# Reordered start of the kernel: AdaLN modulation columns computed with a broadcast silu operand into other PSUM banks, with the bias band, flip and lambda work moved after the first layer norm

A Trainium2 kernel in raw Bass, reviewed for correctness before it was run.

## The reference

~~~python
import math
import jax, jax.numpy as jnp
from jax import lax
import numpy as np
D_MODEL = 1024
BATCH = 1
SEQ = 1024
DEPTH = 1
CHUNK = 64
Q_BLOCK = 128
ATTN_WIDTH = D_MODEL // 2
POOL_WIDTH = D_MODEL - ATTN_WIDTH
DIFF_HEAD_DIM = 64
N_ATTN_HEADS = ATTN_WIDTH // (2 * DIFF_HEAD_DIM)
POOL_WINDOWS = (2, 4, 8, 16)
N_POOL_GROUPS = len(POOL_WINDOWS)
POOL_GROUP = POOL_WIDTH // N_POOL_GROUPS
IN_COLS = 3 * ATTN_WIDTH + POOL_WIDTH
N_BUCKETS = 32
MAX_DISTANCE = 128
N_EXPERTS = 32
TOP_K = 4
D_FF = D_MODEL
SWIGLU_LIMIT = 7.0
SWIGLU_ALPHA = 1.702
EXPERT_BLOCK = 128
DEEPNORM_ALPHA = (2.0 * DEPTH) ** 0.25
DEEPNORM_BETA = (8.0 * DEPTH) ** -0.25
LN_EPS = 1e-5
kernel_name = "hybrid_diffattn_pool_moe_deepnorm_adaln"
def layer_norm(x, g=None, b=None, eps=LN_EPS):
    xf = x.astype(jnp.float32)
    mu = jnp.mean(xf, axis=-1, keepdims=True)
    var = jnp.mean(jnp.square(xf - mu), axis=-1, keepdims=True)
    y = (xf - mu) * lax.rsqrt(var + eps)
    if g is not None:
        y = y * g.astype(jnp.float32) + b.astype(jnp.float32)
    return y.astype(x.dtype)
def rms_norm(x, g, eps=LN_EPS):
    xf = x.astype(jnp.float32)
    y = xf * lax.rsqrt(jnp.mean(jnp.square(xf), axis=-1, keepdims=True) + eps)
    return (y * g.astype(jnp.float32)).astype(x.dtype)
def modulate(h, shift, scale):
    return h * (1.0 + scale[:, None, :]) + shift[:, None, :]
def t5_bucket(rel):
    nb = N_BUCKETS // 2
    ret = (rel > 0).astype(jnp.int32) * nb
    n = jnp.abs(rel)
    max_exact = nb // 2
    nf = jnp.maximum(n, 1).astype(jnp.float32)
    large = max_exact + (jnp.log(nf / max_exact) / math.log(MAX_DISTANCE / max_exact)
                         * (nb - max_exact)).astype(jnp.int32)
    large = jnp.minimum(large, nb - 1)
    return ret + jnp.where(n < max_exact, n, large)
def diff_attention(q, k, v, lam, rel_bias):
    S = q.shape[1]
    scale = DIFF_HEAD_DIM ** -0.5
    neg = jnp.finfo(jnp.float32).min
    outs = []
    for i in range(S // Q_BLOCK):
        q0 = i * Q_BLOCK
        kend = q0 + Q_BLOCK
        qb = q[:, q0:kend]
        kb = k[:, :kend]
        vb = v[:, :kend]
        s = jnp.einsum('bqhmd,bkhmd->bhmqk', qb, kb).astype(jnp.float32) * scale
        qpos = q0 + jnp.arange(Q_BLOCK, dtype=jnp.int32)
        kpos = jnp.arange(kend, dtype=jnp.int32)
        bias = rel_bias.astype(jnp.float32)[t5_bucket(kpos[None, :] - qpos[:, None])]
        bias = jnp.transpose(bias, (2, 0, 1))
        mask = (kpos[None, :] // CHUNK) <= (qpos[:, None] // CHUNK)
        s = jnp.where(mask, s + bias[None, :, None], neg)
        p = jax.nn.softmax(s, axis=-1)
        a = p[:, :, 0] - lam * p[:, :, 1]
        outs.append(jnp.einsum('bhqk,bkhe->bqhe', a.astype(vb.dtype), vb))
    return jnp.concatenate(outs, axis=1)
def pool_mixer(u, w_pool, b_pool, pool_scale):
    B, S, C = u.shape
    uf = u.astype(jnp.float32)
    cs = jnp.concatenate([jnp.zeros((B, 1, C), jnp.float32), jnp.cumsum(uf, axis=1)], axis=1)
    t = jnp.arange(S, dtype=jnp.int32)
    groups = []
    for g, w in enumerate(POOL_WINDOWS):
        lo_c, hi_c = g * POOL_GROUP, (g + 1) * POOL_GROUP
        lo = jnp.maximum(t + 1 - w, 0)
        win_sum = cs[:, 1:, lo_c:hi_c] - cs[:, lo, lo_c:hi_c]
        cnt = jnp.minimum(t + 1, w).astype(jnp.float32)[None, :, None]
        groups.append(win_sum / cnt - uf[..., lo_c:hi_c])
    pooled = jnp.stack(groups, axis=2).astype(u.dtype)
    y = jnp.einsum('bsgc,gcd->bsgd', pooled, w_pool) + b_pool
    return y.reshape(B, S, C) * pool_scale
def moe_ffn(h, w_router, b_router, w_gate_up, b_gate_up, w_down, b_down):
    N, D = h.shape
    logits = (h @ w_router + b_router).astype(jnp.float32)
    top_v, top_i = lax.top_k(logits, TOP_K)
    gates = jax.nn.softmax(top_v, axis=-1)
    NK = N * TOP_K
    flat_e = top_i.reshape(-1).astype(jnp.int32)
    flat_tok = jnp.arange(NK, dtype=jnp.int32) // TOP_K
    flat_g = gates.reshape(-1)
    order = jnp.argsort(flat_e)
    sorted_e = flat_e[order]
    sorted_tok = flat_tok[order]
    sorted_g = flat_g[order]
    counts = jnp.bincount(flat_e, length=N_EXPERTS).astype(jnp.int32)
    padded = ((counts + EXPERT_BLOCK - 1) // EXPERT_BLOCK) * EXPERT_BLOCK
    pad_end = jnp.cumsum(padded)
    pad_start = pad_end - padded
    start = jnp.cumsum(counts) - counts
    rank = jnp.arange(NK, dtype=jnp.int32) - start[sorted_e]
    dest = pad_start[sorted_e] + rank
    n_blocks = -(-NK // EXPERT_BLOCK) + N_EXPERTS
    P = n_blocks * EXPERT_BLOCK
    row_tok = jnp.full((P,), N, jnp.int32).at[dest].set(sorted_tok)
    h_pad = jnp.concatenate([h, jnp.zeros((1, D), h.dtype)], axis=0)[row_tok]
    h_pad = h_pad.reshape(n_blocks, EXPERT_BLOCK, D)
    block_e = jnp.searchsorted(pad_end, jnp.arange(n_blocks, dtype=jnp.int32) * EXPERT_BLOCK, side='right')
    block_e = jnp.minimum(block_e, N_EXPERTS - 1).astype(jnp.int32)
    def expert_block(args):
        xb, e = args
        hgu = xb @ w_gate_up[e] + b_gate_up[e]
        gate = jnp.minimum(hgu[:, :D_FF], SWIGLU_LIMIT)
        up = jnp.clip(hgu[:, D_FF:], -SWIGLU_LIMIT, SWIGLU_LIMIT)
        act = (up + 1.0) * (gate * jax.nn.sigmoid(SWIGLU_ALPHA * gate))
        return act @ w_down[e] + b_down[e]
    y_pad = lax.map(expert_block, (h_pad, block_e)).reshape(P, D)
    y_sorted = y_pad[dest] * sorted_g[:, None].astype(y_pad.dtype)
    return jax.ops.segment_sum(y_sorted, sorted_tok, num_segments=N)
def setup_inputs(seed: int = 0) -> dict:
    key = jax.random.key(seed)
    ks = jax.random.split(key, 26)
    f32 = jnp.float32
    nrm = lambda k, shape, s: jax.random.normal(k, shape, f32) * s
    D, L, E, H = D_MODEL, DEPTH, N_EXPERTS, N_ATTN_HEADS
    return {
        "x": nrm(ks[0], (BATCH, SEQ, D), 1.0),
        "c": nrm(ks[1], (BATCH, D), 1.0),
        "w_ada": nrm(ks[2], (L, D, 6 * D), 0.5 * D ** -0.5),
        "b_ada": nrm(ks[3], (L, 6 * D), 0.01),
        "w_in": nrm(ks[4], (L, D, IN_COLS), D ** -0.5),
        "lambda_q1": nrm(ks[5], (L, DIFF_HEAD_DIM), 0.1),
        "lambda_k1": nrm(ks[6], (L, DIFF_HEAD_DIM), 0.1),
        "lambda_q2": nrm(ks[7], (L, DIFF_HEAD_DIM), 0.1),
        "lambda_k2": nrm(ks[8], (L, DIFF_HEAD_DIM), 0.1),
        "subln_g": 1.0 + nrm(ks[9], (L, 2 * DIFF_HEAD_DIM), 0.1),
        "rel_bias": nrm(ks[10], (N_BUCKETS, H), 0.5),
        "w_pool": nrm(ks[11], (L, N_POOL_GROUPS, POOL_GROUP, POOL_GROUP), POOL_GROUP ** -0.5),
        "b_pool": nrm(ks[12], (L, N_POOL_GROUPS, POOL_GROUP), 0.01),
        "pool_scale": 1.0 + nrm(ks[13], (L, POOL_WIDTH), 0.1),
        "w_out": nrm(ks[14], (L, D, D), D ** -0.5 * DEEPNORM_BETA),
        "ln1_g": 1.0 + nrm(ks[15], (L, D), 0.1),
        "ln1_b": nrm(ks[16], (L, D), 0.01),
        "w_router": nrm(ks[17], (L, D, E), D ** -0.5),
        "b_router": nrm(ks[18], (L, E), 0.01),
        "w_gate_up": nrm(ks[19], (L, E, D, 2 * D_FF), D ** -0.5),
        "b_gate_up": nrm(ks[20], (L, E, 2 * D_FF), 0.01),
        "w_down": nrm(ks[21], (L, E, D_FF, D), D_FF ** -0.5 * DEEPNORM_BETA),
        "b_down": nrm(ks[22], (L, E, D), 0.01),
        "ln2_g": 1.0 + nrm(ks[23], (L, D), 0.1),
        "ln2_b": nrm(ks[24], (L, D), 0.01),
    }
def reference(x, c, w_ada, b_ada, w_in, lambda_q1, lambda_k1, lambda_q2, lambda_k2, subln_g,
              rel_bias, w_pool, b_pool, pool_scale, w_out, ln1_g, ln1_b, w_router, b_router,
              w_gate_up, b_gate_up, w_down, b_down, ln2_g, ln2_b):
    B, S, D = x.shape
    A = ATTN_WIDTH
    cond = jax.nn.silu(c)
    for l in range(DEPTH):
        mod = cond @ w_ada[l] + b_ada[l]
        sh1, sc1, g1, sh2, sc2, g2 = jnp.split(mod, 6, axis=-1)
        h = modulate(layer_norm(x), sh1, sc1)
        proj = h @ w_in[l]
        q = proj[..., :A].reshape(B, S, N_ATTN_HEADS, 2, DIFF_HEAD_DIM)
        k = proj[..., A:2 * A].reshape(B, S, N_ATTN_HEADS, 2, DIFF_HEAD_DIM)
        v = proj[..., 2 * A:3 * A].reshape(B, S, N_ATTN_HEADS, 2 * DIFF_HEAD_DIM)
        u = proj[..., 3 * A:]
        lam_init = 0.8 - 0.6 * math.exp(-0.3 * l)
        lam = (jnp.exp(jnp.sum(lambda_q1[l].astype(jnp.float32) * lambda_k1[l].astype(jnp.float32)))
               - jnp.exp(jnp.sum(lambda_q2[l].astype(jnp.float32) * lambda_k2[l].astype(jnp.float32)))
               + lam_init)
        o = diff_attention(q, k, v, lam, rel_bias)
        o = rms_norm(o, subln_g[l]) * (1.0 - lam_init)
        p = pool_mixer(u, w_pool[l], b_pool[l], pool_scale[l])
        mix = jnp.concatenate([o.reshape(B, S, A), p], axis=-1) @ w_out[l]
        x = layer_norm(DEEPNORM_ALPHA * x + g1[:, None, :] * mix, ln1_g[l], ln1_b[l])
        h2 = modulate(layer_norm(x), sh2, sc2)
        y = moe_ffn(h2.reshape(B * S, D), w_router[l], b_router[l], w_gate_up[l], b_gate_up[l],
                    w_down[l], b_down[l]).reshape(B, S, D)
        x = layer_norm(DEEPNORM_ALPHA * x + g2[:, None, :] * y, ln2_g[l], ln2_b[l])
    return x
_drawn_inputs = setup_inputs
def setup_inputs(seed=0):
    import zlib
    import numpy as np
    out = dict(_drawn_inputs(seed))
    spreads = {}
    factors = {'b_ada': 6.403,
     'lambda_q1': 200.0,
     'lambda_k1': 8.0,
     'lambda_q2': 8.0,
     'lambda_k2': 8.0,
     'subln_g': 5.283,
     'rel_bias': 4.17,
     'b_pool': 8.0,
     'pool_scale': 5.219,
     'ln1_b': 4.928,
     'b_router': 25.421,
     'b_gate_up': 54.578,
     'b_down': 39.984,
     'ln2_b': 5.711}
    for name, (base, spread) in spreads.items():
        noise = np.random.default_rng([zlib.crc32(name.encode()), seed]).standard_normal(out[name].shape)
        drawn = base * np.exp(spread * noise) if base else spread * noise
        out[name] = __import__('jax').numpy.asarray(drawn.astype(out[name].dtype))
    for name, factor in factors.items():
        out[name] = (out[name] * factor).astype(out[name].dtype)
    return out
~~~

## The kernel before

This version passed the check below.

Parts that the change does not touch are left out, as marked.

~~~python
from contextlib import ExitStack
import concourse.bass as bass
from concourse import mybir
ALU = mybir.AluOpType
ACT = mybir.ActivationFunctionType
F32 = mybir.dt.float32
BF16 = mybir.dt.bfloat16
I32 = mybir.dt.int32
U32 = mybir.dt.uint32
AX = mybir.AxisListType.X
P = 128
D = 1024
S = 1024
KT = D // P
TT = S // P
HEADS = 4
HD = 64
WINDOWS = (2, 4, 8, 16)
PAD = max(WINDOWS)
E = 32
TOPK = 4
SLOTS = 1024
GROUP = 384
WIDTHS = tuple(range(P, GROUP + 1, 32))
MAX_GROUPS = 42
X_PER_BANK = {1: 4, 2: 2, 3: 1}
STEPS_HEAD = 56
GT = 48
CHUNK = 8 * 512
ALPHA = 2.0 ** 0.25
EPS = 1e-5
FIN_POOL = (1, 3, 5, 7)
LIMIT = 7.0
SIG = 1.702
LAM_INIT = 0.2
MASKED = -1.0e30
NEAR = 2 * P
REL = 3 * P
def build(nc, x, cols_in, rows_in, lnrows, rel_bias, bucket_hot, w_ada, w_head, w_u, w_pool,
          w_out, w_router, w_gu, w_dn, b_moe, out):
    bias_dram = nc.dram_tensor("bias_dram", [HEADS, REL], F32, kind="Internal").ap()
    h2_dram = nc.dram_tensor("h2_dram", [2 * S, D], F32, kind="Internal").ap()
    acc_dram = nc.dram_tensor("acc_dram", [2 * S, D], F32, kind="Internal").ap()
    slot_dram = nc.dram_tensor("slot_dram", [E * SLOTS + P, 2], I32, kind="Internal").ap()
    with ExitStack() as ctx:
        def sb(name, shape, dt=F32):
            return ctx.enter_context(nc.sbuf_tensor(name, shape, dt))
        def sem(name):
            return ctx.enter_context(nc.semaphore(name))
# ... lines 50 to 95 left out
        ps = ctx.enter_context(nc.psum_tensor("ps", [P, 8, 512], F32))
        def bank(b, n=1):
            return ps[:, b:b + n, :].rearrange("p b n -> p (b n)")
        X = xarea[:].rearrange("p (t d) -> p t d", t=TT)
        hT = harea[:].rearrange("p (k s) -> p k s", k=KT)
        whead = ring[:, 1, 0:KT * 384].rearrange("p (k n) -> p k n", k=KT)
        wu = ring[:, 0, :].rearrange("p (k n) -> p k n", k=KT)
        adac = [ring[:, i, :].rearrange("p (k n) -> p k n", k=KT) for i in range(4)]
        att = ring[:, 2:4, :].rearrange("p a n -> p (a n)")
        qT = att[:, 0:1024]
        kT = att[:, 1024:2048]
        vv = att[:, 2048:3072]
        pr = att[:, 3072:7168].rearrange("p (a m s) -> p a m s", a=2, m=2)
        aT = att[:, 7168:8192]
        mixT = ring[:, 4:6, :].rearrange("p a n -> p (a n)").rearrange("p (k s) -> p k s", k=KT)
        xh = mixT
        hot = ubuf[0:E, 0, 0:REL]
        brow = ubuf[0:HEADS, 1, 0:REL]
        nearup = ubuf[:, 2, 0:HEADS * NEAR]
        flip = near[:, 0, 0:P]
        silu_wide = ubuf[:].rearrange("p i n -> p (i n)")[:, 0:KT * P].rearrange("p (k m) -> p k m", k=KT)
        wout = [ring[:, i, :].rearrange("p (k n) -> p k n", k=KT) for i in range(2)]
        oall = rows[:, 0:4, :].rearrange("p a n -> p (a n)").rearrange("p (q h e) -> p q h e", q=TT, h=HEADS)
        tmp = ring[:, 2:4, :].rearrange("p a n -> p (a n)").rearrange("p (i d) -> p i d", i=8)
        r1, x1, ax, xn, h2 = (tmp[:, i, :] for i in range(5))
        h2T = tmp[:, 5, :].rearrange("p (k s) -> p k s", k=KT)
        hotk = rows[:, 0, :].rearrange("p (j e) -> p j e", e=E)
        logits = rows[:, 2, 0:TT * E].rearrange("p (t e) -> p t e", e=E)
        mask = rows[:, 2, TT * E:2 * TT * E].rearrange("p (t e) -> p t e", e=E)
        hotr = rows[:, 1, :].rearrange("p (j e) -> p j e", e=E)
        slotpat = near[:].rearrange("p h n -> p (h n)").bitcast(I32)
        xg = xarea[:, 0:3 * D].rearrange("p (b d) -> p b d", b=3)
        ysb = xarea[:, 3 * D:6 * D].rearrange("p (b d) -> p b d", b=3)
        xT = harea[:, 0:KT * GROUP].rearrange("p (k n) -> p k n", k=KT)
        actT = harea[:, KT * GROUP:2 * KT * GROUP].rearrange("p (k n) -> p k n", k=KT)
        yT = harea[:, 6144:6144 + 2 * GROUP].rearrange("p (i n) -> p i n", i=2)
        et = xarea[:, 6 * D:6 * D + 4 * GROUP].rearrange("p (i n) -> p i n", i=4)
        eg = et[:, 0:2, :]
# ... lines 134 to 141 left out
        small_loaded = sem("small_loaded")
        x_loaded = [sem(f"x_loaded{i}") for i in range(2)]
        ada_loaded = [sem(f"ada_loaded{i}") for i in range(4)]
        wu_loaded = sem("wu_loaded")
        head_loaded = sem("head_loaded")
# ... lines 147 to 152 left out
        sig_ready = sem("sig_ready")
        silu_ready = sem("silu_ready")
        brow_psum = sem("brow_psum")
        brow_ready = sem("brow_ready")
# ... lines 157 to 256 left out
        def _(sp):
            sp.dma_start(cols[:], cols_in).then_inc(cols_loaded, 16)
            for hf in range(2):
                sp.dma_start(X[:, 4 * hf:4 * hf + 4, :],
                             x[hf * 512:hf * 512 + 512, :].rearrange("(t p) d -> p t d", p=P)).then_inc(x_loaded[hf], 16)
            for i in range(4):
                sp.dma_start(ring[:, i, :], w_ada[i]).then_inc(ada_loaded[i], 16)
            sp.dma_start(relb[:], rel_bias).then_inc(small_loaded, 16)
            sp.dma_start(hot, bucket_hot).then_inc(small_loaded, 16)
# ... lines 266 to 269 left out
            sp.dma_start(bias_dram, brow).then_inc(brow_stored, 16)
            sp.wait_ge(ada_psum, 1)
            sp.dma_start(ring[:, 0, :], w_u).then_inc(wu_loaded, 16)
            sp.wait_ge(ada_psum, 2)
            sp.dma_start(ring[:, 1, 0:KT * 384], w_head[0]).then_inc(head_loaded, 16)
            sp.wait_ge(brow_stored, 16)
            band = bass.AP(bias_dram.tensor, 0, [[1, P], [REL, HEADS], [1, NEAR]])
            sp.dma_start(nearup.rearrange("p (h n) -> p h n", h=HEADS), band).then_inc(near_loaded, 16)
            with sp.Fori(1, HEADS) as h:
                sp.wait_ge(qkv_psum, 3 * h)
# ... lines 280 to 286 left out
            for i in range(2):
                sp.dma_start(ring[:, 2 + i % 2, :], w_ada[4 + i]).then_inc(ada_loaded[2 + i % 2], 16)
            sp.wait_ge(oT_psum, TT)
            sp.dma_start(rows[:], lnrows[0:5].partition_broadcast(P)).then_inc(rows_loaded, 16)
            for i in range(2, 8):
                sp.wait_ge(row_psum, i - 1)
                sp.dma_start(ring[:, 2 + i % 2, :], w_ada[4 + i]).then_inc(ada_loaded[2 + i % 2], 16)
            sp.wait_ge(zero_ready, 1)
            sp.dma_start(slot_dram[0:E * SLOTS, :].rearrange("(p a) c -> p (a c)", p=P), slotpat[:, 0:512]).then_inc(slots_cleared, 16)
# ... lines 296 to 332 left out
        def _(pool):
# ... lines 334 to 347 left out
            pool.affine_select(out=tri[:], in_=tri[:], compare_op=ALU.is_gt, fill=0.0, base=0,
                               pattern=[[1, P]], channel_multiplier=-1).then_inc(consts, 1)
            pool.iota(iote[:, 0, :], [[1, E]], base=0, channel_multiplier=0, allow_small_or_imprecise_dtypes=True).then_inc(consts, 1)
            pool.iota(iote[:, 1, :], [[SLOTS, E]], base=0, channel_multiplier=0, allow_small_or_imprecise_dtypes=True).then_inc(consts, 1)
            pool.iota(cnt16[:, 0, :], [[1, PAD]], base=1, channel_multiplier=0, allow_small_or_imprecise_dtypes=True).then_inc(consts, 1)
            pool.iota(tokid[:], [[P, TT]], base=0, channel_multiplier=1).then_inc(consts, 1)
            pool.iota(iog[:], [[1, GT]], base=0, channel_multiplier=0, allow_small_or_imprecise_dtypes=True).then_inc(consts, 1)
            pool.wait_ge(on_ready, 1)
            pool.iota(slotpat[:, 512:768], [[1, 256]], base=0, channel_multiplier=256).then_inc(pat_step, 1)
# ... lines 357 to 367 left out
            for j in range(TT * TOPK):
                pool.indirect_dma_start(out=slot_dram, out_offset=bass.IndirectOffsetOnAxis(ap=desti[:, j:j + 1], axis=0),
                                        in_=entry[:, j // TOPK, j % TOPK, :], in_offset=None,
                                        bounds_check=E * SLOTS - 1, oob_is_err=True).then_inc(slots_written, 16)
            pool.wait_ge(slots_written, 16 * TT * TOPK)
            pool.wait_ge(pads_stored, 16 * 8)
# ... lines 374 to 378 left out
            def gather(n, blocks, row, total):
# ... lines 380 to 384 left out
                for b in range(blocks):
                    pool.indirect_dma_start(out=xg[:, b, :], out_offset=None, in_=h2_dram,
                                            in_offset=bass.IndirectOffsetOnAxis(ap=code_in[:, b, 0:1], axis=0),
                                            bounds_check=2 * S - 1, oob_is_err=True).then_inc(gathered, 16)
                pool.wait_ge(gathered, 16 * total)
                pool.sem_inc(x_here, 1)
# ... lines 391 to 401 left out
            with pool.Fori(0, MAX_GROUPS) as g:
                w = pool.value_load(gtab[0:1, bass.ds(g, 1)], min_val=0, max_val=4 * GROUP + 3)
                with pool.If(w > 0):
# ... lines 405 to 420 left out
                    for blocks in (1, 2, 3):
                        with pool.If(nb == blocks):
                            pool.wait_ge(y_ready, 8 * g + 24)
                            absorb()
                            for b in range(blocks):
                                pool.indirect_dma_start(out=acc_dram, out_offset=bass.IndirectOffsetOnAxis(ap=code_out[:, b, 0:1], axis=0),
                                                        in_=ysb[:, b, :], in_offset=None, bounds_check=2 * S - 1,
                                                        oob_is_err=True, compute_op=ALU.add).then_inc(scattered, 16)
                            pool.wait_ge(scattered, 16 * total)
                            pool.sem_inc(y_added, 1)
                    pool.sem_inc(pool_waited, 1)
            pool.sem_inc(experts_done, 1)
            pool.wait_ge(rows_loaded, 32)
            for t in FIN_POOL:
                pool.wait_ge(fn_ready, t + 1)
                pool.tensor_tensor(fin[:, t, :], fin[:, t, :], rows[:, 3, :], ALU.mult).then_inc(fg_ready, 1)
        @block.tensor
        def _(pe):
            mm = nc.tensor.matmul
            tr = nc.tensor.transpose
            pe.wait_ge(small_loaded, 80)
            mm(ps[0:HEADS, 7, 0:REL], relb[:], hot, start=True, stop=True).then_inc(brow_psum, 1)
            pe.wait_ge(silu_ready, 1)
            def ada_cols(c, w, col):
                for ct in range(4):
                    for k in range(KT):
                        last = mm(ps[:, 6, col + ct:col + ct + 1], w[:, k, ct * P:(ct + 1) * P], silu[:, 0, k:k + 1],
                                  start=(k == 0), stop=(k == KT - 1))
                return last
            for i in range(4):
                pe.wait_ge(ada_loaded[i], 16)
                ada_cols(i, adac[i], 4 * i).then_inc(ada_psum, 1)
            pe.wait_ge(near_loaded, 16)
            pe.wait_ge(consts, 3)
            for i in range(2):
                last = mm(ps[:, i, :], flip, nearup[:, i * 512:(i + 1) * 512], start=True, stop=True)
            last.then_inc(flip_psum, 1)
            for hf in range(2):
                pe.wait_ge(xh_ready, 4 * hf + 4)
                for k in range(KT):
                    n = 8 * hf + k
                    if n >= 2:
                        pe.wait_ge(h_ready, n - 1)
                    for b in range(4):
                        last = tr(ps[:, 4 + n % 2, b * P:(b + 1) * P], xh[:, 4 * hf + b, k * P:(k + 1) * P], ident[:])
                    last.then_inc(h_psum, 1)
            pe.wait_ge(h_ready, 16)
            pe.wait_ge(wu_loaded, 16)
            pe.wait_ge(near_ready, 1)
            def pool_map(g):
                pe.wait_ge(pooled_ready, g + 1)
                if g:
                    pe.wait_ge(pool_out, g)
                for hf in range(2):
                    last = mm(ps[:, 4 + hf, :], wpool[:, g, :], ubuf[:, 2, PAD + hf * 512:PAD + hf * 512 + 512], start=True, stop=True)
                last.then_inc(pool_psum, 1)
            for g in range(4):
                if g >= 2:
                    pe.wait_ge(u_ready, g - 1)
                for hf in range(2):
                    for k in range(KT):
                        last = mm(ps[:, 2 * (g % 2) + hf, :], wu[:, k, g * P:(g + 1) * P], hT[:, k, hf * 512:hf * 512 + 512],
                                  start=(k == 0), stop=(k == KT - 1))
                last.then_inc(u_psum, 1)
# ... lines 485 to 489 left out
            with pe.Fori(0, HEADS) as h:
                pe.wait_ge(head_loaded, 16 * h + 16)
                pe.wait_ge(p_ready, 16 * h + 16)
                for j in range(2):
                    for hf in range(2):
                        for k in range(KT):
                            last = mm(ps[:, 2 * j + hf, :], whead[:, k, j * P:(j + 1) * P], hT[:, k, hf * 512:hf * 512 + 512],
                                      start=(k == 0), stop=(k == KT - 1))
                    last.then_inc(qkv_psum, 1)
                pe.wait_ge(at_ready, TT * h + TT)
                for t in range(TT):
                    for k in range(KT):
                        last = mm(ps[:, 4 + t // 4, (t % 4) * P:(t % 4 + 1) * P], hT[:, k, t * P:(t + 1) * P],
                                  whead[:, k, 2 * P:3 * P], start=(k == 0), stop=(k == KT - 1))
                last.then_inc(qkv_psum, 1)
                pe.wait_ge(qk_ready, 2 * h + 2)
                pe.wait_ge(v_ready, h + 1)
                def scores(q):
                    kend = (q + 1) * P
                    for m in range(2):
                        if q:
                            pe.wait_ge(p_ready, 16 * h + 16 + 2 * (q - 1) + m + 1)
                        for c in range(0, kend, 512):
                            n = min(512, kend - c)
                            last = mm(ps[:, 2 * m + c // 512, 0:n], qT[m * HD:(m + 1) * HD, q * P:(q + 1) * P],
                                      kT[m * HD:(m + 1) * HD, c:c + n], start=True, stop=True)
                        last.then_inc(s_psum, 1)
                def values(q):
# ... lines 518 to 523 left out
                    for c in range(q + 1):
                        last = mm(ps[:, 6, 0:P], aT[:, c * P:(c + 1) * P], vv[:, c * P:(c + 1) * P], start=(c == 0), stop=(c == q))
                    last.then_inc(o_psum, 1)
                scores(0)
# ... lines 528 to 531 left out
            pe.wait_ge(on_ready, 1)
            for q in range(TT):
                if q >= 2:
                    pe.wait_ge(oT_ready, q - 1)
                for h in range(HEADS):
                    last = tr(ps[:, 4 + q % 2, h * P:(h + 1) * P], oall[:, q, h, :], ident[:])
                last.then_inc(oT_psum, 1)
            pe.wait_ge(silu_ready, 2)
            for i in range(6):
                pe.wait_ge(ada_loaded[2 + i % 2], 16 * (i // 2 + 2))
                if i >= 2:
                    pe.wait_ge(row_ready, i - 1)
                for k in range(KT):
                    last = mm(ps[:, 2 + i % 2, :], silu_wide[:, k, :], adac[2 + i % 2][:, k, :], start=(k == 0), stop=(k == KT - 1))
                last.then_inc(row_psum, 1)
            for i in range(2):
                pe.wait_ge(ada_loaded[2 + i], 16 * 5)
                ada_cols(i, adac[2 + i], 16 + 4 * i).then_inc(row_psum, 1)
            pe.wait_ge(oT_ready, TT)
            pe.wait_ge(wout_loaded, 32)
            pe.wait_ge(row_ready, 6)
            def router(t):
                pe.wait_ge(h2_ready, t + 1)
                if t:
                    pe.wait_ge(h2T_ready, 2 * t)
                for k in range(KT):
                    last = tr(ps[:, 4 + k // 4, (k % 4) * P:(k % 4 + 1) * P], h2[:, k * P:(k + 1) * P], ident[:])
                    if k % 4 == 3:
                        last.then_inc(h2T_psum, 1)
                pe.wait_ge(h2T_ready, 2 * t + 2)
                for k in range(KT):
                    last = mm(ps[:, 6, t * E:(t + 1) * E], h2T[:, k, :], wrout[:, k, :], start=(k == 0), stop=(k == KT - 1))
                last.then_inc(log_psum, 1)
            for t in range(TT):
                if t >= 2:
                    pe.wait_ge(mix_read, t - 1)
                for hf in range(2):
                    for k in range(KT):
                        last = mm(ps[:, 2 * (t % 2) + hf, :], mixT[:, k, t * P:(t + 1) * P], wout[hf][:, k, :],
                                  start=(k == 0), stop=(k == KT - 1))
                last.then_inc(mix_psum, 1)
                if t:
                    if t == 1:
                        pe.wait_ge(mod_ready, 2)
                    router(t - 1)
            router(TT - 1)
            pe.wait_ge(mask_ready, 1)
            pe.wait_ge(consts, 9)
            for t in range(TT):
                for u in range(t + 1):
                    mm(ps[:, 7, t * E:(t + 1) * E], tri[:] if u == t else ones[:], maskb[:, u, :], start=(u == 0), stop=(u == t))
            for u in range(TT):
                last = mm(ps[:, 7, TT * E:TT * E + E], ones[:], maskb[:, u, :], start=(u == 0), stop=(u == TT - 1))
            last.then_inc(rank_psum, 1)
            def turn_x(n, blocks, w=0):
# ... lines 587 to 651 left out
            with pe.Fori(0, MAX_GROUPS) as g:
                key = nc.snap(key_reg, min_val=0, max_val=4 * GROUP + 3)
                def width_among(ws):
                    if len(ws) == 1:
# ... lines 656 to 660 left out
                        down(g, w)
                    else:
                        half = len(ws) // 2
                        with pe.If(key < 4 * ws[half]):
                            width_among(ws[:half])
                        with pe.Else():
                            width_among(ws[half:])
                        pe.sem_inc(pe_left, 1)
                with pe.If(key > 0):
                    width_among(WIDTHS)
        @block.scalar
        def _(act):
            A = nc.scalar.activation
            act.wait_ge(cols_loaded, 16)
            A(silu[:, 1, :], cols[:, 0:KT], ACT.Sigmoid).then_inc(sig_ready, 1)
            act.wait_ge(lam_prod, 1)
            A(lam[:, 2:4], lam[:, 0:2], ACT.Exp).then_inc(lam_ready, 1)
            def root(n):
                act.wait_ge(var_ready, n + 1)
                A(ln[:, 1:2], ln[:, 0:1], ACT.Sqrt).then_inc(root_ready, 1)
            for t in range(TT):
                root(t)
                act.wait_ge(norm_ready, t + 1)
                A(xh[:, t, :], X[:, t, :], ACT.Identity, bias=ln[:, 3:4], scale=ln[:, 2:3]).then_inc(xh_ready, 1)
            act.wait_ge(mod_ready, 1)
            for n in range(16):
                act.wait_ge(h_psum, n + 1)
                A(hT[:, n % 8, (n // 8) * 512:(n // 8) * 512 + 512], ps[:, 4 + n % 2, :], ACT.Identity,
                  bias=mod[:, n % 8:n % 8 + 1], scale=mod[:, 8 + n % 8:9 + n % 8]).then_inc(h_ready, 1)
            act.sem_inc(p_ready, 16)
            act.sem_inc(at_ready, TT)
            with act.Fori(0, HEADS) as h:
                for j in range(2):
                    act.wait_ge(qkv_psum, 3 * h + j + 1)
                    A((qT, kT)[j], bank(2 * j, 2), ACT.Copy, scale=(HD ** -0.5, 1.0)[j]).then_inc(qk_ready, 1)
                act.wait_ge(qkv_psum, 3 * h + 3)
                A(vv, bank(4, 2), ACT.Copy).then_inc(v_ready, 1)
                def probs(q):
                    kend = (q + 1) * P
                    for m in range(2):
                        act.wait_ge(max_ready, 2 * (TT * h + q) + m + 1)
                        if m == 0:
                            act.wait_ge(at_psum, TT * h + q + 1)
                        A(pr[:, q % 2, m, 0:kend], bank(2 * m, 2)[:, 0:kend], ACT.Exp, bias=sm[:, m, 1:2],
                          accum_out=sm[:, m, 2:3]).then_inc(p_ready, 1)
                def evac(q):
                    act.wait_ge(at_psum, TT * h + q + 1 + 2)
                    A(aT[:, 0:(q + 1) * P], bank(4, 2)[:, 0:(q + 1) * P], ACT.Copy).then_inc(at_ready, 1)
                probs(0)
                for q in range(TT):
# ... lines 711 to 733 left out
            act.wait_ge(gexp_in, 1)
            A(topf[:], topf[:], ACT.Exp).then_inc(gexp_ready, 1)
            def sigmoids(g, w):
                for j in range(KT):
# ... lines 738 to 740 left out
            def move_down(g, w):
                act.wait_ge(bdg_ready, g + 1)
                for d in range(KT):
                    act.wait_ge(dn_psum, 8 * g + 8 + d + 1)
                    act.wait_ge(yt_psum, 8 * g + 8 + d - 1)
                    A(yT[:, d % 2, 0:w], ps[:, 4 + d % 2, 0:w], ACT.Identity, bias=bdg[:, d:d + 1],
                      scale=mod[:, 16 + d:17 + d]).then_inc(yT_ready, 1)
            def load_biases(e):
                act.dma_start(bex[:], b_moe[bass.ds(e, 1)].rearrange("a p n -> (a p) n")).then_inc(bex_loaded, 16)
# ... lines 750 to 782 left out
        def _(dve):
            V = nc.vector
# ... lines 785 to 789 left out
            roots = [0]
            def stats(src, n, first_free=None):
                for i in range(2):
                    ins = V.bn_stats(st[:, i, :], src[:, i * 512:(i + 1) * 512])
                    if i:
                        link(ins)
                    else:
                        ins.then_inc(dve_step, 1)
                        step[0] += 1
                link(V.bn_aggr(mv[:], st[:, 0:2, :].rearrange("p a b -> p (a b)")))
                if first_free:
                    dve.wait_ge(*first_free)
                V.tensor_scalar(ln[:, 0:1], mv[:, 1:2], EPS, None, ALU.add).then_inc(var_ready, 1)
                dve.wait_ge(root_ready, roots[0] + 1)
                roots[0] += 1
                link(V.reciprocal(ln[:, 2:3], ln[:, 1:2]))
                V.scalar_tensor_tensor(out=ln[:, 3:4], in0=mv[:, 0:1], scalar=-1.0, in1=ln[:, 2:3],
                                       op0=ALU.mult, op1=ALU.mult).then_inc(norm_ready, 1)
                dve.wait_ge(norm_ready, n + 1)
            dve.wait_ge(sig_ready, 1)
            V.tensor_tensor(silu[:, 0, :], silu[:, 1, :], cols[:, 0:KT], ALU.mult).then_inc(silu_ready, 1)
            dve.wait_ge(small_loaded, 80)
            lv = vecs[:, E:].rearrange("p (a b d) -> p a b d", a=2, b=2)
            link(V.tensor_tensor(lamv[:], lv[:, :, 0, :], lv[:, :, 1, :], ALU.mult))
            V.tensor_reduce(lam[:, 0:2], lamv[:], AX, ALU.add).then_inc(lam_prod, 1)
            dve.wait_ge(brow_psum, 1)
            link(V.tensor_copy(brow, ps[0:HEADS, 7, 0:REL]))
            V.tensor_scalar(brow, brow, brow[:, 0:1], None, ALU.subtract).then_inc(brow_ready, 1)
            dve.wait_ge(lam_ready, 1)
            link(V.tensor_tensor(lam[:, 4:5], lam[:, 3:4], lam[:, 2:3], ALU.subtract))
            link(V.tensor_scalar(lam[:, 5:6], lam[:, 4:5], -LAM_INIT, None, ALU.add))
            for t in range(TT):
                if t % 4 == 0:
                    dve.wait_ge(x_loaded[t // 4], 16)
                stats(X[:, t, :], t, (xh_ready, t) if t else None)
            dve.wait_ge(ada_psum, 4)
            link(V.tensor_tensor(mod[:, 0:16], ps[:, 6, 0:16], cols[:, 8:24], ALU.add))
            V.tensor_scalar(mod[:, 8:16], mod[:, 8:16], 1.0, None, ALU.add).then_inc(mod_ready, 1)
            dve.wait_ge(flip_psum, 1)
            V.tensor_copy(near[:].rearrange("p h n -> p (h n)"), bank(0, 2)).then_inc(near_ready, 1)
            dve.wait_ge(near_ready, 1)
            link(V.memset(near[0:HD, :, P + HD:NEAR], MASKED))
            dve.wait_ge(consts, 9)
            link(V.reciprocal(cnt16[:, 1, :], cnt16[:, 0, :]))
            link(V.memset(ubuf[:, :, 0:PAD], 0.0))
            for g, w in enumerate(WINDOWS):
                dve.wait_ge(u_psum, g + 1)
                ins = V.tensor_copy(ubuf[:, 0, PAD:], bank(2 * (g % 2), 2))
                ins.then_inc(u_ready, 1)
                dve.wait_ge(u_ready, g + 1)
                if g:
                    dve.wait_ge(pool_psum, g)
                src, n = 0, 1
                while n < w:
                    dst = 1 if src != 1 else 2
                    link(V.tensor_tensor(ubuf[:, dst, PAD:], ubuf[:, src, PAD:], ubuf[:, src, PAD - n:PAD + S - n], ALU.add))
                    src, n = dst, 2 * n
                edge = V.tensor_tensor(cedge[:, 0:w], ubuf[:, src, PAD:PAD + w], cnt16[:, 1, 0:w], ALU.mult)
                link(edge)
                link(V.scalar_tensor_tensor(out=ubuf[:, 2, PAD:], in0=ubuf[:, src, PAD:], scalar=1.0 / w,
                                            in1=ubuf[:, 0, PAD:], op0=ALU.mult, op1=ALU.subtract))
                V.tensor_tensor(ubuf[:, 2, PAD:PAD + w], cedge[:, 0:w], ubuf[:, 0, PAD:PAD + w], ALU.subtract).then_inc(pooled_ready, 1)
                dve.wait_ge(pool_psum, g + 1)
                V.tensor_scalar(mixT[:, 4 + g, :], bank(4, 2), cols[:, 33 + g:34 + g], cols[:, 37 + g:38 + g],
                                ALU.add, ALU.mult).then_inc(pool_out, 1)
            V.tensor_copy(silu_wide, silu[:, 0, :].unsqueeze(2).to_broadcast([P, KT, P])).then_inc(silu_ready, 1)
            dve.sem_inc(o_ready, 1)
            dve.sem_inc(at_psum, 2)
            loop_base = step[0]
            with dve.Fori(0, HEADS) as h:
# ... lines 860 to 864 left out
                def softmax_max(q):
                    kend = (q + 1) * P
                    nk = min(NEAR, kend)
                    for m in range(2):
                        dve.wait_ge(s_psum, 2 * (TT * h + q) + m + 1)
                        s = bank(2 * m, 2)
                        hlink(V.tensor_tensor(s[:, kend - nk:kend], s[:, kend - nk:kend],
                                              near[:, bass.ds(h, 1), NEAR - nk:].rearrange("p a n -> p (a n)"), ALU.add))
                        hlink(V.tensor_reduce(sm[:, m, 0:1], s[:, 0:kend], AX, ALU.max))
                        V.tensor_scalar(sm[:, m, 1:2], sm[:, m, 0:1], -1.0, None, ALU.mult).then_inc(max_ready, 1)
                def combine(q):
                    kend = (q + 1) * P
                    dve.wait_ge(p_ready, 16 * h + 16 + 2 * q + 2)
                    hlink(V.reciprocal(sm[:, :, 3:4], sm[:, :, 2:3]))
                    hlink(V.tensor_scalar(sm[:, 1, 3:4], sm[:, 1, 3:4], lam[:, 5:6], None, ALU.mult))
                    hlink(V.tensor_scalar(pr[:, q % 2, 0, 0:kend], pr[:, q % 2, 0, 0:kend], sm[:, 0, 3:4], None, ALU.mult))
                    V.scalar_tensor_tensor(out=pr[:, q % 2, 0, 0:kend], in0=pr[:, q % 2, 1, 0:kend], scalar=sm[:, 1, 3:4],
                                           in1=pr[:, q % 2, 0, 0:kend], op0=ALU.mult, op1=ALU.add).then_inc(a_ready, 1)
                def keep(q):
                    dve.wait_ge(o_psum, TT * h + q + 1)
                    V.tensor_scalar(oall[:, q, bass.ds(h, 1), :].rearrange("p a e -> p (a e)"), ps[:, 6, 0:P], 1.0, None,
                                    ALU.mult).then_inc(o_ready, 1)
                softmax_max(0)
# ... lines 888 to 901 left out
            roots[0] += 1
            link(V.reciprocal(ss[:, 2, :], ss[:, 1, :]))
            V.tensor_tensor(oflat, oflat, ss[:, 2, :].unsqueeze(2).to_broadcast([P, TT * HEADS, P]), ALU.mult).then_inc(on_ready, 1)
            for q in range(TT):
                dve.wait_ge(oT_psum, q + 1)
                V.tensor_scalar(mixT[:, 0:HEADS, q * P:(q + 1) * P], ps[:, 4 + q % 2, :].rearrange("p (h s) -> p h s", h=HEADS),
                                cols[:, 32:33], 1.0 - LAM_INIT, ALU.mult, ALU.mult).then_inc(oT_ready, 1)
            dve.wait_ge(rows_loaded, 16)
            for i in range(6):
                dve.wait_ge(row_psum, i + 1)
                dst = rows[:, i // 2, (i % 2) * 512:(i % 2) * 512 + 512]
                V.scalar_tensor_tensor(out=dst, in0=ps[:, 2 + i % 2, :], scalar=1.0 if i >= 4 else 0.0,
                                       in1=dst, op0=ALU.add, op1=ALU.add).then_inc(row_ready, 1)
            dve.wait_ge(row_ready, 6)
            dve.wait_ge(row_psum, 8)
            V.tensor_tensor(mod[:, 16:24], ps[:, 6, 16:24], cols[:, 24:32], ALU.add).then_inc(mod_ready, 1)
            dve.wait_ge(pat_step, 1)
            link(V.memset(slotpat[:, 0:512], 0))
            V.tensor_scalar(slotpat[:, 0:512].rearrange("p (r c) -> p r c", c=2)[:, :, 0], slotpat[:, 512:768],
                            SLOTS - 1, S, ALU.bitwise_and, ALU.bitwise_or).then_inc(zero_ready, 1)
            for t in range(TT):
                dve.wait_ge(mix_psum, t + 1)
                V.tensor_tensor(r1, bank(2 * (t % 2), 2), rows[:, 0, :], ALU.mult).then_inc(mix_read, 1)
                dve.wait_ge(mix_read, t + 1)
                link(V.scalar_tensor_tensor(out=r1, in0=X[:, t, :], scalar=ALPHA, in1=r1, op0=ALU.mult, op1=ALU.add))
                stats(r1, TT + 2 * t, (xn_ready, 2 * t) if t else None)
                dve.wait_ge(xg_ready, 2 * t + 1)
                V.tensor_tensor(x1, xn, rows[:, 4, :], ALU.add).then_inc(x1_ready, 1)
                dve.wait_ge(x1_ready, t + 1)
                stats(x1, TT + 2 * t + 1, (xn_ready, 2 * t + 1))
                dve.wait_ge(xg_ready, 2 * t + 2)
                if t:
# ... lines 934 to 938 left out
            link(V.tensor_tensor(logits, ps[:, 6, 0:TT * E].rearrange("p (t e) -> p t e", e=E),
                                 vecs[:, 0:E].unsqueeze(1).to_broadcast([P, TT, E]), ALU.add))
            for t in range(TT):
                link(V.max(top[:, t, :], logits[:, t, :]))
                link(V.max_index(topi[:, t, :], top[:, t, :], logits[:, t, :]))
            V.tensor_tensor(topf[:], top[:, :, 0:TOPK], top[:, :, 0:1].to_broadcast([P, TT, TOPK]), ALU.subtract).then_inc(gexp_in, 1)
            link(V.tensor_copy(dest[:].rearrange("p (t k) -> p t k", k=TOPK), topi[:, :, 0:TOPK]))
            link(V.tensor_tensor(hotk, iote[:, 0:1, :].to_broadcast([P, TT * TOPK, E]),
                                 dest[:].unsqueeze(2).to_broadcast([P, TT * TOPK, E]), ALU.is_equal))
            link(V.tensor_reduce(mask, hotk.rearrange("p (t k) e -> p t e k", k=TOPK), AX, ALU.add))
            V.tensor_copy(maskb[:], mask).then_inc(mask_ready, 1)
            dve.wait_ge(gexp_ready, 1)
            link(V.tensor_reduce(gsum[:, 0, :], topf[:], AX, ALU.add))
            link(V.reciprocal(gsum[:, 1, :], gsum[:, 0, :]))
            link(V.tensor_tensor(entry[:, :, :, 1].bitcast(F32), topf[:], gsum[:, 1, :].unsqueeze(2).to_broadcast([P, TT, TOPK]), ALU.mult))
            link(V.tensor_copy(entry[:, :, :, 0], tokid[:].unsqueeze(2).to_broadcast([P, TT, TOPK])))
            dve.wait_ge(rank_psum, 1)
            link(V.tensor_tensor(mask, ps[:, 7, 0:TT * E].rearrange("p (t e) -> p t e", e=E),
                                 iote[:, 1:2, :].to_broadcast([P, TT, E]), ALU.add))
            for t in range(TT):
                ins = V.tensor_tensor(hotr[:, t * TOPK:(t + 1) * TOPK, :], hotk[:, t * TOPK:(t + 1) * TOPK, :],
# ... lines 960 to 1014 left out
            def activate(g, w):
                dve.wait_ge(bex_loaded, 16 * g + 16)
                dve.wait_ge(yT_ready, 8 * g + 8)
                V.tensor_tensor(bdg[:], bex[:, 16:24], mod[:, 16:24], ALU.mult).then_inc(bdg_ready, 1)
                def finish(j):
                    dve.wait_ge(esig_ready, 8 * g + j + 1)
# ... lines 1021 to 1044 left out
            def results(g, blocks):
                dve.wait_ge(codes_held, g + 1)
                dve.wait_ge(y_added, g + 1)
                for d in range(KT):
                    dve.wait_ge(yt_psum, 8 * g + 8 + d + 1)
                    V.tensor_tensor(ysb[:, 0:blocks, d * P:(d + 1) * P],
                                    ps[:, 6 + d % 2, 0:blocks * P].rearrange("p (b n) -> p b n", n=P),
                                    code_out[:, 0:blocks, 1:2].bitcast(F32).to_broadcast([P, blocks, P]), ALU.mult).then_inc(y_ready, 1)
            dve.sem_inc(gu_read, 2)
            dve.sem_inc(y_ready, 16)
# ... lines 1055 to 1082 left out
            for hf in range(2):
# ... lines 1084 to 1098 left out
                part = slice(4 * hf, 4 * hf + 4)
                V.tensor_scalar(fln[:, 0, part], fmv[:, part, 1], EPS, None, ALU.add).then_inc(fvar_ready, 1)
                dve.wait_ge(froot_ready, hf + 1)
                link(V.reciprocal(fln[:, 2, part], fln[:, 1, part]))
# ... lines 1103 to 1122 left out
def kernel(**inputs):
# ... lines 1124 to 1159 left out
    args = [nc.dram_tensor(k, v.shape, mybir.dt.from_np(v.dtype), kind="ExternalInput").ap() for k, v in arrays.items()]
    out = nc.dram_tensor("out_0_dram", (1, S, D), F32, kind="ExternalOutput").ap()
# ... lines 1162 to 1165 left out
~~~

## The change

The modulation vector and the first layer norm should come first, so that the transposes and the modulated activations are not held up by the relative-bias table and its DRAM round trip. The silu vector is copied 128 wide into the still unused `harea`, so each of the first modulation columns comes from a 128-column matmul into banks 0 to 3; the late columns, `mod[:, 16:24]`, use `silu_wide` and banks 4 and 5. The first column of each block is then read. The bias row, the flip matmul and the lambda exponentials fill time further on.

~~~diff
--- before.py
+++ after.py
@@ -113,8 +113,9 @@
         brow = ubuf[0:HEADS, 1, 0:REL]
         nearup = ubuf[:, 2, 0:HEADS * NEAR]
         flip = near[:, 0, 0:P]
         silu_wide = ubuf[:].rearrange("p i n -> p (i n)")[:, 0:KT * P].rearrange("p (k m) -> p k m", k=KT)
+        silu_early = harea[:, 0:KT * P].rearrange("p (k m) -> p k m", k=KT)
         wout = [ring[:, i, :].rearrange("p (k n) -> p k n", k=KT) for i in range(2)]
         oall = rows[:, 0:4, :].rearrange("p a n -> p (a n)").rearrange("p (q h e) -> p q h e", q=TT, h=HEADS)
         tmp = ring[:, 2:4, :].rearrange("p a n -> p (a n)").rearrange("p (i d) -> p i d", i=8)
         r1, x1, ax, xn, h2 = (tmp[:, i, :] for i in range(5))
@@ -437,25 +438,21 @@
         @block.tensor
         def _(pe):
             mm = nc.tensor.matmul
             tr = nc.tensor.transpose
+            def ada_cols(w, bank0, wide):
+                for ct in range(4):
+                    for k in range(KT):
+                        last = mm(ps[:, bank0, ct * P:(ct + 1) * P], w[:, k, ct * P:(ct + 1) * P], wide[:, k, :],
+                                  start=(k == 0), stop=(k == KT - 1))
+                return last
+            pe.wait_ge(silu_ready, 1)
+            for i in range(4):
+                pe.wait_ge(ada_loaded[i], 16)
+                ada_cols(adac[i], i, silu_early).then_inc(ada_psum, 1)
             pe.wait_ge(small_loaded, 80)
             mm(ps[0:HEADS, 7, 0:REL], relb[:], hot, start=True, stop=True).then_inc(brow_psum, 1)
-            pe.wait_ge(silu_ready, 1)
-            def ada_cols(c, w, col):
-                for ct in range(4):
-                    for k in range(KT):
-                        last = mm(ps[:, 6, col + ct:col + ct + 1], w[:, k, ct * P:(ct + 1) * P], silu[:, 0, k:k + 1],
-                                  start=(k == 0), stop=(k == KT - 1))
-                return last
-            for i in range(4):
-                pe.wait_ge(ada_loaded[i], 16)
-                ada_cols(i, adac[i], 4 * i).then_inc(ada_psum, 1)
-            pe.wait_ge(near_loaded, 16)
             pe.wait_ge(consts, 3)
-            for i in range(2):
-                last = mm(ps[:, i, :], flip, nearup[:, i * 512:(i + 1) * 512], start=True, stop=True)
-            last.then_inc(flip_psum, 1)
             for hf in range(2):
                 pe.wait_ge(xh_ready, 4 * hf + 4)
                 for k in range(KT):
                     n = 8 * hf + k
@@ -463,8 +460,12 @@
                         pe.wait_ge(h_ready, n - 1)
                     for b in range(4):
                         last = tr(ps[:, 4 + n % 2, b * P:(b + 1) * P], xh[:, 4 * hf + b, k * P:(k + 1) * P], ident[:])
                     last.then_inc(h_psum, 1)
+            pe.wait_ge(near_loaded, 16)
+            for i in range(2):
+                last = mm(ps[:, i, :], flip, nearup[:, i * 512:(i + 1) * 512], start=True, stop=True)
+            last.then_inc(flip_psum, 1)
             pe.wait_ge(h_ready, 16)
             pe.wait_ge(wu_loaded, 16)
             pe.wait_ge(near_ready, 1)
             def pool_map(g):
@@ -543,12 +544,12 @@
                     pe.wait_ge(row_ready, i - 1)
                 for k in range(KT):
                     last = mm(ps[:, 2 + i % 2, :], silu_wide[:, k, :], adac[2 + i % 2][:, k, :], start=(k == 0), stop=(k == KT - 1))
                 last.then_inc(row_psum, 1)
+            pe.wait_ge(oT_ready, TT)
             for i in range(2):
                 pe.wait_ge(ada_loaded[2 + i], 16 * 5)
-                ada_cols(i, adac[2 + i], 16 + 4 * i).then_inc(row_psum, 1)
-            pe.wait_ge(oT_ready, TT)
+                ada_cols(adac[2 + i], 4 + i, silu_wide).then_inc(row_psum, 1)
             pe.wait_ge(wout_loaded, 32)
             pe.wait_ge(row_ready, 6)
             def router(t):
                 pe.wait_ge(h2_ready, t + 1)
@@ -672,10 +673,8 @@
         def _(act):
             A = nc.scalar.activation
             act.wait_ge(cols_loaded, 16)
             A(silu[:, 1, :], cols[:, 0:KT], ACT.Sigmoid).then_inc(sig_ready, 1)
-            act.wait_ge(lam_prod, 1)
-            A(lam[:, 2:4], lam[:, 0:2], ACT.Exp).then_inc(lam_ready, 1)
             def root(n):
                 act.wait_ge(var_ready, n + 1)
                 A(ln[:, 1:2], ln[:, 0:1], ACT.Sqrt).then_inc(root_ready, 1)
             for t in range(TT):
@@ -686,8 +685,10 @@
             for n in range(16):
                 act.wait_ge(h_psum, n + 1)
                 A(hT[:, n % 8, (n // 8) * 512:(n // 8) * 512 + 512], ps[:, 4 + n % 2, :], ACT.Identity,
                   bias=mod[:, n % 8:n % 8 + 1], scale=mod[:, 8 + n % 8:9 + n % 8]).then_inc(h_ready, 1)
+            act.wait_ge(lam_prod, 1)
+            A(lam[:, 2:4], lam[:, 0:2], ACT.Exp).then_inc(lam_ready, 1)
             act.sem_inc(p_ready, 16)
             act.sem_inc(at_ready, TT)
             with act.Fori(0, HEADS) as h:
                 for j in range(2):
@@ -806,30 +807,31 @@
                 V.scalar_tensor_tensor(out=ln[:, 3:4], in0=mv[:, 0:1], scalar=-1.0, in1=ln[:, 2:3],
                                        op0=ALU.mult, op1=ALU.mult).then_inc(norm_ready, 1)
                 dve.wait_ge(norm_ready, n + 1)
             dve.wait_ge(sig_ready, 1)
-            V.tensor_tensor(silu[:, 0, :], silu[:, 1, :], cols[:, 0:KT], ALU.mult).then_inc(silu_ready, 1)
+            link(V.tensor_tensor(silu[:, 0, :], silu[:, 1, :], cols[:, 0:KT], ALU.mult))
+            V.tensor_copy(silu_early, silu[:, 0, :].unsqueeze(2).to_broadcast([P, KT, P])).then_inc(silu_ready, 1)
+            for t in range(TT):
+                if t % 4 == 0:
+                    dve.wait_ge(x_loaded[t // 4], 16)
+                stats(X[:, t, :], t, (xh_ready, t) if t else None)
+            dve.wait_ge(ada_psum, 4)
+            link(V.tensor_tensor(mod[:, 0:16], bank(0, 4).rearrange("p (n m) -> p n m", m=P)[:, :, 0], cols[:, 8:24], ALU.add))
+            V.tensor_scalar(mod[:, 8:16], mod[:, 8:16], 1.0, None, ALU.add).then_inc(mod_ready, 1)
             dve.wait_ge(small_loaded, 80)
             lv = vecs[:, E:].rearrange("p (a b d) -> p a b d", a=2, b=2)
             link(V.tensor_tensor(lamv[:], lv[:, :, 0, :], lv[:, :, 1, :], ALU.mult))
             V.tensor_reduce(lam[:, 0:2], lamv[:], AX, ALU.add).then_inc(lam_prod, 1)
             dve.wait_ge(brow_psum, 1)
             link(V.tensor_copy(brow, ps[0:HEADS, 7, 0:REL]))
             V.tensor_scalar(brow, brow, brow[:, 0:1], None, ALU.subtract).then_inc(brow_ready, 1)
-            dve.wait_ge(lam_ready, 1)
-            link(V.tensor_tensor(lam[:, 4:5], lam[:, 3:4], lam[:, 2:3], ALU.subtract))
-            link(V.tensor_scalar(lam[:, 5:6], lam[:, 4:5], -LAM_INIT, None, ALU.add))
-            for t in range(TT):
-                if t % 4 == 0:
-                    dve.wait_ge(x_loaded[t // 4], 16)
-                stats(X[:, t, :], t, (xh_ready, t) if t else None)
-            dve.wait_ge(ada_psum, 4)
-            link(V.tensor_tensor(mod[:, 0:16], ps[:, 6, 0:16], cols[:, 8:24], ALU.add))
-            V.tensor_scalar(mod[:, 8:16], mod[:, 8:16], 1.0, None, ALU.add).then_inc(mod_ready, 1)
             dve.wait_ge(flip_psum, 1)
             V.tensor_copy(near[:].rearrange("p h n -> p (h n)"), bank(0, 2)).then_inc(near_ready, 1)
             dve.wait_ge(near_ready, 1)
             link(V.memset(near[0:HD, :, P + HD:NEAR], MASKED))
+            dve.wait_ge(lam_ready, 1)
+            link(V.tensor_tensor(lam[:, 4:5], lam[:, 3:4], lam[:, 2:3], ALU.subtract))
+            link(V.tensor_scalar(lam[:, 5:6], lam[:, 4:5], -LAM_INIT, None, ALU.add))
             dve.wait_ge(consts, 9)
             link(V.reciprocal(cnt16[:, 1, :], cnt16[:, 0, :]))
             link(V.memset(ubuf[:, :, 0:PAD], 0.0))
             for g, w in enumerate(WINDOWS):
@@ -913,9 +915,9 @@
                 V.scalar_tensor_tensor(out=dst, in0=ps[:, 2 + i % 2, :], scalar=1.0 if i >= 4 else 0.0,
                                        in1=dst, op0=ALU.add, op1=ALU.add).then_inc(row_ready, 1)
             dve.wait_ge(row_ready, 6)
             dve.wait_ge(row_psum, 8)
-            V.tensor_tensor(mod[:, 16:24], ps[:, 6, 16:24], cols[:, 24:32], ALU.add).then_inc(mod_ready, 1)
+            V.tensor_tensor(mod[:, 16:24], bank(4, 2).rearrange("p (n m) -> p n m", m=P)[:, :, 0], cols[:, 24:32], ALU.add).then_inc(mod_ready, 1)
             dve.wait_ge(pat_step, 1)
             link(V.memset(slotpat[:, 0:512], 0))
             V.tensor_scalar(slotpat[:, 0:512].rearrange("p (r c) -> p r c", c=2)[:, :, 0], slotpat[:, 512:768],
                             SLOTS - 1, S, ALU.bitwise_and, ALU.bitwise_or).then_inc(zero_ready, 1)
~~~

## The check

The check is the build for the chip, then a run in the instruction-level simulator with its race detector on. The run must end, and the outputs must be finite and agree with the reference within bounds. The ways it can end:

A. it passes
B. a data race: two accesses to the same memory (SBUF, PSUM or DRAM) that nothing orders, a PSUM bank conflict among them
C. a semaphore race: a wait that different increments can meet, or an increment or clear that is not ordered with a wait and can change what the wait sees
D. deadlock or hang: instructions wait on each other for ever, whether the build finds the cycle, the simulator stops, or the run times out
E. NaN or inf turns up in an output or on the way
F. wrong values: finite, but they differ from the reference by more than the check allows
G. a read of memory that was never written or still holds another tile's data, or an access out of bounds
H. the build refuses the kernel: no space, an operand or instruction that the hardware rules do not allow, or a check of the builder such as low-precision accumulation
I. the chip stops the program with an error

## The review, before the run

**`silu_early` against `hT` (same bytes).** `silu_early` is `harea[:, 0:1024]`, which is exactly `hT[:, 0, :]`.
- DVE writes it once and increments `silu_ready`. PE waits on that before reading.
- The first overwrite is ACT's `hT[:, 0, 0:512]`, which comes after `act.wait_ge(mod_ready, 1)`.
- DVE raises `mod_ready` only after `dve.wait_ge(ada_psum, 4)`, so all 128 PE matmuls have finished. The order is closed.
- The silu product is now under `link`, so the broadcast copy reads settled data.

**Banks 0 to 3.** The ada groups fill bank `i` with four 128-column accumulation groups, run one after another. The PSUM page says a start flag clears written-bits and not data, so finished groups in the bank survive.
- DVE reads `bank(0, 4)` as `[P, 16, 128][:, :, 0]`. Entry 4i+ct is bank i, column ct·128, which matches `mod[:, 0:16]`. Every element read has been written.
- The next writer is the flip matmul into banks 0 and 1, which has no direct wait on the DVE read. It follows the transposes, whose last trip has `pe.wait_ge(h_ready, 14)`.
- `h_ready` needs ACT past `mod_ready`, and the linked DVE read precedes `mod_ready`. This is transitive but complete.
- Banks 2 and 3 are next written by the u matmuls, later still. Banks 0 and 1 are protected there by `pe.wait_ge(near_ready, 1)`.

**Banks 4 and 5, late modulation.** The last DVE readers are the `oT` evacuations. `pe.wait_ge(oT_ready, TT)` now stands before these groups.
- DVE reads them after `row_psum` 8, which is six rows plus two.
- The next PE writer is `router(0)`, after `pe.wait_ge(mod_ready, 2)`. The mix matmuls in between use banks 0 to 3.

**`silu_wide` lifetime.** It is now also read by the last two groups, so `ubuf` must live until `row_psum` 8 and not 6.
- DVE passes `row_psum` 8 before going on. SP passes `zero_ready`, which DVE raises after that.
- No visible code rewrites `ubuf` in between. This deserves the least trust, because some aliases are not shown.

**Deadlock.**
- PE: ada needs `silu_ready` and loads. Brow needs `small_loaded` 80. The transposes need `xh_ready` and `h_ready`.
- DVE: stats need only X and ACT's roots and `xh_ready`. `mod` needs `ada_psum` 4. `brow_psum` was issued by PE before the transposes.
- SP: the band load needs `brow_ready`, and DVE reaches that without needing `flip_psum`.
- `near_loaded` then releases the flip, and `flip_psum` releases DVE.
- ACT's Exp waits on `lam_prod`, raised before DVE waits on `flip_psum`. `lam_ready` is waited on only afterwards. No cycle.
- Moving `oT_ready` is safe, since DVE completes that loop before the row additions.

**Ring.** `w_u` and `w_head[0]` still wait on `ada_psum` 1 and 2. Slots 2 and 3 keep their counts, with five loads each against `16 * 5`. `xh` is slots 4 and 5, away from ada.

**`ubuf` and `near`.** `nearup` stays until the flip, and the pad memset follows `flip_psum`. `near` is overwritten only after `flip_psum`. `flip` and `ident` remain behind `consts` 3.

**Lambda.** `lam[:, 5:6]` is linked before the head loop, and its only visible reader is `combine`.

**Counts.** `silu_ready` is still 1 then 2, `mod_ready` 1 then 2, `ada_psum` 4. The extra `link` adds a `dve_step` at trace time, before `loop_base = step[0]`, so the loop waits follow.

**Legality and numerics.** The output is `[128, 128]` fp32 within one bank. The vector add has one PSUM input, and the VectorE page's ordering warning is met by `link`. The K order is unchanged, so values and routing should match the earlier version. `cols` is loaded before `sig_ready`.

Chances: A 91%, B 3%, C 1%, D 2%, E 0.5%, F 1%, G 0.5%, H 0.5%, I 0.5%.

Forecast: A

## The result

The version passed the check.

## Which parts matter

Each of these was run through the same check:

- the change without its part at lines 547 to 677 (from `for i in range(2):`) of the kernel before: was refused by the build ("ValueError: Slice must be None, int, slice, DynSlice, or RuntimeValue /   line 1166, in kernel: build(nc, *args, out) /   line 438, in build: @block.tensor")
- the change without its part at lines 810 to 827 (from `V.tensor_tensor(silu[:, 0, :], silu[:, 1, :], cols[:, 0:KT], ALU.mult)`) of the kernel before: read memory that it had not written, or went out of bounds ("RuntimeError: Attempt to read data for sbuf tensor harea (id: 8) accessed memory that's uninitialized")

## Why

**The reuse of `harea` holds.** `silu_early` is `harea[:, 0:KT * P]`, which is the first 1024 columns and so the same bytes as `hT[:, 0, :]`. One DVE copy writes it and raises `silu_ready`, and PE waits on that before its first matmul.

ACT overwrites the bytes only after `act.wait_ge(mod_ready, 1)`. DVE raises `mod_ready` after `dve.wait_ge(ada_psum, 4)`, so all four `ada_cols` calls are done by then. The copy is needed: the run without lines 810 to 827 stopped with an uninitialized read of `harea`. In that run the old product raised `silu_ready`, but nothing had filled the buffer.

**Banks 0 to 3 hold.** Column index 4i+ct lies at bank i, offset ct·128. That is element n of `bank(0, 4).rearrange("p (n m) -> p n m", m=P)[:, :, 0]`, so `mod[:, 0:16]` receives the same products in the same k order as before. The four groups in a bank run one after another, each over all k. Had k been the outer loop, each new start flag would have cleared the bits of groups still summing (not run).

The flip matmuls are the next writers of banks 0 and 1. Before them PE runs the transposes, whose last trip (n = 15) waits for `h_ready` 14. ACT can raise that only past `mod_ready`, which follows the linked DVE read.

**Banks 4 and 5 hold.** `pe.wait_ge(oT_ready, TT)` now stands before the late groups, so every `oT` evacuation has read its bank. The row waits point the same way, because DVE raises `row_ready` only after that loop. Whether they alone would satisfy the race detector is not run.

DVE reads the late columns after `row_psum` 8, which is six rows plus two `ada_cols` calls. The next PE writer, `router(0)`, waits for `mod_ready` 2.

The run without lines 547 to 677 does not test this. It kept the old call `ada_cols(i, adac[2 + i], 16 + 4 * i)` against the new parameters `(w, bank0, wide)`. A ring view therefore became the bank index, and the build refused the slice.

**No cycle of waits.** Once the Exp moved behind ACT's roots, the DVE wait on `lam_ready` had to move behind the statistics too. In code order, ACT's roots come first and the Exp now follows all sixteen `h_psum` trips. DVE's `lam_ready` wait now comes after the statistics, `mod_ready`, `lam_prod` and `near`.

If that DVE wait had stayed ahead of the statistics, DVE would wait for the Exp. ACT would sit earlier, in `root(0)`, waiting for a `var_ready` that DVE raises only past its own wait. The second run restored that old DVE order, but it ended at the uninitialized read, so this deadlock is not run.

The flip chain is open as well. DVE raises `mod_ready`, `lam_prod` and `brow_ready` before it waits on `flip_psum`.

**What the evidence does not settle.** `silu_wide` is now read until `row_psum` 8. The pass shows that nothing the simulator tracks disturbs it, but some code around `ubuf` is left out. The definitions of `link` and `hlink` and the wait before the bias store are left out too. No run isolates the moved `oT_ready` wait or the moved flip.

## On a chip

The Trainium skill's page "PSUM — Partial Sum Buffer" says that two engines in one bank and quadrant at the same time raise an error and can lose or corrupt data. The code's semaphores should exclude this for banks 0 to 5, but no run on a chip is shown. Whether the new order is faster is not shown either.

## The review in hindsight

The forecast was right. The deciding step was to follow each reused place to its next writer: `silu_early` to ACT's first `hT` write, and banks 0 and 1 to the flip. Both were closed through `mod_ready`, which sits behind `dve.wait_ge(ada_psum, 4)` and the linked read. The review called the second chain "transitive but complete", and the printed lines bear that out.

It also checked the moved Exp against the moved `lam_ready` wait, the pair most able to deadlock, and the count of `row_psum` 8. Its doubt about `silu_wide` was fairly placed, since part of the code around `ubuf` is left out; the pass closed it for the simulator.

No real flaw stands out. Its statement that the band load depends on `brow_ready` rests on a wait that is not printed, but the order of the printed lines fits it.

## What to carry to other kernels

When a step borrows a buffer ahead of its usual owner, find the instruction that fills it and the owner's first write, and name the semaphore chain that puts the borrower's last read before that write. The run without the copy shows that a semaphore raised by another instruction does not make the buffer written.

When a helper's parameters change, check every call: one old call left in place was enough for the build to refuse the kernel. When several accumulation groups share a PSUM bank and quadrant, check that each finishes before the next one's start flag.
